# A change to a kernel

A Trainium2 kernel in raw Bass. Each change is traced through the code before it is run; then its result is given, and at the end why.

## The inputs

From the reference program:

~~~python
D_MODEL = 1024
BATCH = 1
SEQ = 512
DEPTH = 2
CTX_LEN = 256
GRID_W = 64
N_EVEN = (DEPTH + 1) // 2
N_ODD = DEPTH // 2
N_MOD = 9
D_FF = 2816
NORM_EPS = 1e-6
NEG_INF = -1e30
ROPE_BASE = 10000.0
NA_HEADS = 8
NA_HD = 64
NA_WIN_H = 8
NA_WIN_W = 16
NA_QB_W = 16
NA_KB_W = NA_QB_W + NA_WIN_W
NA_PROJ = 3 * NA_HEADS * NA_HD
DN_HEADS = 4
DN_DK = 128
DN_DV = 128
DN_CONV = 5
DN_CHUNK = 64
DN_QKV = DN_HEADS * (2 * DN_DK + DN_DV)
DN_PROJ = DN_QKV + DN_HEADS * DN_DV + 4 * DN_HEADS
EVEN_PROJ = NA_PROJ + DN_PROJ
EVEN_MIX_W = NA_HEADS * NA_HD + DN_HEADS * DN_DV
SWA_HEADS = 16
SWA_KV_HEADS = 4
SWA_HD = 64
SWA_WINDOW = 128
SWA_BLOCK = 128
ODD_PROJ = (SWA_HEADS + 2 * SWA_KV_HEADS) * SWA_HD
ODD_MIX_W = SWA_HEADS * SWA_HD
kernel_name = "hybrid_na_deltanet_swa_prefix_dit"
_drawn_inputs = setup_inputs
def setup_inputs(seed: int = 0) -> dict:
    key = jax.random.key(seed)
    ks = jax.random.split(key, 20)
    f32 = jnp.float32
    def nrm(k, shape, fan_in, gain=1.0):
        return jax.random.normal(k, shape, f32) * (gain * fan_in ** -0.5)
    dt = jnp.exp(jax.random.uniform(ks[14], (N_EVEN, 2, DN_HEADS), f32, math.log(1e-3), math.log(1e-1)))
    return {
        "x": jax.random.normal(ks[0], (BATCH, SEQ, D_MODEL), f32),
        "c": jax.random.normal(ks[1], (BATCH, D_MODEL), f32),
        "ctx": jax.random.normal(ks[2], (BATCH, CTX_LEN, D_MODEL), f32),
        "c_ctx": jax.random.normal(ks[3], (D_MODEL,), f32),
        "ada_w": nrm(ks[4], (DEPTH, D_MODEL, N_MOD * D_MODEL), D_MODEL, 0.5),
        "ada_b": 0.02 * jax.random.normal(ks[5], (DEPTH, N_MOD * D_MODEL), f32),
        "norm_g": 1.0 + 0.02 * jax.random.normal(ks[6], (DEPTH, 3, D_MODEL), f32),
        "ffn_w_up": nrm(ks[7], (DEPTH, 2, D_MODEL, 2 * D_FF), D_MODEL),
        "ffn_w_down": nrm(ks[8], (DEPTH, 2, D_FF, D_MODEL), D_FF),
        "even_w_in": nrm(ks[9], (N_EVEN, D_MODEL, EVEN_PROJ), D_MODEL),
        "even_w_out": nrm(ks[10], (N_EVEN, EVEN_MIX_W, D_MODEL), EVEN_MIX_W),
        "na_rpb": 0.1 * jax.random.normal(ks[11], (N_EVEN, NA_HEADS, 2 * NA_WIN_H - 1, 2 * NA_WIN_W - 1), f32),
        "dn_conv_w": nrm(ks[12], (N_EVEN, DN_CONV, DN_QKV), DN_CONV),
        "dn_a_log": jnp.log(jax.random.uniform(ks[13], (N_EVEN, 2, DN_HEADS), f32, 1.0, 16.0)),
        "dn_dt_bias": dt + jnp.log(-jnp.expm1(-dt)),
        "dn_norm_w": 1.0 + 0.02 * jax.random.normal(ks[15], (N_EVEN, DN_DV), f32),
        "odd_w_in": nrm(ks[16], (N_ODD, D_MODEL, ODD_PROJ), D_MODEL),
        "odd_w_out": nrm(ks[17], (N_ODD, ODD_MIX_W, D_MODEL), ODD_MIX_W),
        "swa_sink": jax.random.normal(ks[18], (N_ODD, SWA_HEADS), f32),
        "final_norm_g": 1.0 + 0.02 * jax.random.normal(ks[19], (D_MODEL,), f32),
    }
def setup_inputs(seed=0):
    import zlib
    import numpy as np
    out = dict(_drawn_inputs(seed))
    spreads = {}
    factors = {'norm_g': 7.243,
     'na_rpb': 23.609,
     'dn_norm_w': 8.0,
     'swa_sink': 8.0,
     'final_norm_g': 8.127}
    for name, (base, spread) in spreads.items():
        noise = np.random.default_rng([zlib.crc32(name.encode()), seed]).standard_normal(out[name].shape)
        drawn = base * np.exp(spread * noise) if base else spread * noise
        out[name] = __import__('jax').numpy.asarray(drawn.astype(out[name].dtype))
    for name, factor in factors.items():
        out[name] = (out[name] * factor).astype(out[name].dtype)
    return out
~~~

## The kernel

This version passes the check below. Parts that the changes do not touch are left out, as marked.

~~~python
import numpy as np
import concourse.bass as bass
from concourse import mybir
from contextlib import ExitStack
D = 1024
T_LAT, T_CTX = 512, 256
T = T_LAT + T_CTX
P = 128
KD = D // P
DEPTH = 2
N_MOD = 9
D_FF = 2816
# ... lines 13 to 16 left out
NA_HEADS, DN_HEADS, SWA_HEADS, SWA_KV = 8, 4, 16, 4
HD = 64
GRID_W, ROWS = 64, T_LAT // 64
NA_PROJ = 3 * NA_HEADS * HD
# ... lines 21 to 28 left out
NEG = -1e30
# ... lines 30 to 38 left out
def ffn_products(layer, f):
    items = []
    j = 0
    for part, n in enumerate(PARTS):
# ... lines 43 to 47 left out
def insert_before(items, match, extra):
    at = next(i for i, x in enumerate(items) if x[:len(match)] == match)
# ... lines 50 to 52 left out
def ada_plan(items):
    plan = {}
    def over(chosen, chunks):
        for c, chunk in enumerate(chunks):
            plan.setdefault(chosen[len(chosen) * c // len(chunks)], []).append(chunk)
    at = [i for i, x in enumerate(items) if x[0] in ("gate", "up", "down") and x[1:3] == (0, 0)][FUSED:]
    n = next(k for k, i in enumerate(at) if items[i][0] == "down")
    over(at[:n], ada_chunks(0, [2]))
    over(at[n:-2], ada_chunks(0, range(3, N_MOD)))
    over([i for i, x in enumerate(items) if x[0] in ("gate", "up", "down") and x[1:3] == (0, 1)][:-2],
# ... lines 63 to 70 left out
    if mixers:
        s += odd_products()
    s += late(5, ffn_products(1, 1)) + [("norm", 6)]
    return s
SCAN = [[4, 5, 0, 1, 2, 3], [5, 4, 3, 2, 1, 0]]
STEPS = T // P
LEVELS = 7
# ... lines 78 to 84 stand in the diff
        late = units[k - PT_LAG:k - PT_LAG + 1] if k >= PT_LAG else []
        items += [("PT", u) for u in late]
        items += [("S", u) for u in units[k:k + 1]]
        items += [("O", u) for u in late]
    return items
def group_of(u):
    return u // 4 if u < 24 else 6 + (u - 24) // 2
def first_of_group(u):
    return u % (4 if u < 24 else 2) == 0
def last_of_group(u):
    return u % (4 if u < 24 else 2) == (3 if u < 24 else 1)
def even_products():
    s = [("proj", 0, w, i) for w in ("dq", "dk", "dv") for i in range(4)] + [("proj", 0, "ab", 0)]
    s = s[:1] + [("norm", 1)] + s[1:]
    s += [("proj", 0, "z", 0), ("abt",)] + [("proj", 0, "z", i) for i in range(1, 4)]
# ... lines 100 to 123 stand in the diff
    s = []
    order = [("proj", 1, w, i) for w, n in (("k", 2), ("q", 8)) for i in range(n)]
    for i, x in enumerate(order):
        s.append(x)
        if i == 0:
            s.append(("norm", 4))
        else:
            s.append(("rope", i - 1))
        if i == 1:
            s += [("proj", 1, "v", 0), ("proj", 1, "v", 1)]
# ... lines 134 to 137 left out
def weight_slots(items):
    out = []
    for x in items:
        if x[0] in ("gate", "up", "out", "proj"):
            out.append((x, KD, 16 if x[2] == "ab" else P))
        elif x[0] == "down":
            out.append((x, PARTS[x[3]], P))
    return out
def build(nc, a, out, items):
# ... lines 147 to 149 left out
    slot_of = {x: n for n, (x, _, _) in enumerate(slots)}
    slot_at = np.concatenate([[0], np.cumsum([P * k * w for _, k, w in slots])]).tolist()
    number = {x: i for i, x in enumerate(items)}
    plan = ada_plan(items)
    ada_order = ada_chunks(0, [0]) + [c for i in sorted(plan) for c in plan[i]]
    ada_no = {c: n for n, c in enumerate(ada_order)}
    term_no = {c[:2]: n for n, c in enumerate([c for c in ada_order[ADA_FIRST:] if c[2] == KD - 1])}
    on_dve = lambda n: 2 * n
    norm_no = {x: i for i, x in enumerate([x for x in items if x[0] == "norm"])}
    glu_no = {x[1:]: i for i, x in enumerate([x for x in items if x[0] == "up"])}
    no = {kind: {x: i for i, x in enumerate([x for x in items if x[0] == kind])} for kind in {x[0] for x in items}}
    conv_no = {x: i for i, x in enumerate([x for x in items if x[0] == "proj" and x[2] in ("dq", "dk", "dv")])}
    stage_no = {x: i for i, x in enumerate([x for x in items if x[0] == "proj" and x[2] in ("z", "nq", "nk", "nv")])}
    odd_no = {x: i for i, x in enumerate([x for x in items if x[0] == "proj" and x[1] == 1])}
    pt_act_no = {x: i + 1 for i, x in enumerate([x for x in items if x[0] == "PT" and not 16 <= x[1] < 24])}
    proj_order = [x for x in items if x[0] == "proj" and x[1] == 0]
    res_no = {x: i for i, x in enumerate([x for x in items if x[0] in RESIDUAL])}
    squares = {}
    residuals = []
    for x in items:
        if x[0] in RESIDUAL:
            residuals.append(x)
# ... lines 172 to 184 left out
    with ExitStack() as ctx:
        def sb(name, shape, dt=f32):
            return ctx.enter_context(nc.sbuf_tensor(name, shape, dt))
        def sem(name):
            return ctx.enter_context(nc.semaphore(name))
# ... lines 190 to 200 left out
        ident = sb("ident", [P, P])
        eps = sb("eps", [P, 1])
        rows = sb("rows", [P, 40])
# ... lines 204 to 233 left out
        o_acc = db("o_acc", [P, STEPS, 4 * P])
        masks = db("masks", [P, 4 + 2 * LEVELS, P])
        cacc = [db(f"cacc{i}", [P, T]) for i in range(2)]
        n_small = STEPS * 8
        ab, decay, beta, gc, eg, nbe, kdec, egl = (db(n, [P, STEPS, 16 if n == "ab" else 8])
                                               for n in ("ab", "g", "beta", "gc", "eg", "nbe", "kdec", "egl"))
        sp_a, sp_e, ea = db("sp_a", [P, STEPS, 8]), db("sp_e", [P, STEPS, 8]), db("ea", [P, 8])
# ... lines 241 to 244 left out
        nv = vb("nv", [P, 4, T])
# ... lines 246 to 254 left out
        sw_k, sw_vt = ob("sw_k", [P, 2, T]), ob("sw_vt", [P, STEPS, 2 * P])
# ... lines 256 to 266 left out
        dE, dEM, dEQ, dA, dAT, dQS = ([wb(f"{n}{i}", [P, 4, P]) for i in range(4)] for n in ("dE", "dEM", "dEQ", "dA", "dAT", "dQS"))
        guard.close()
        dX, dY, dN, dQK = dEM, dE, dA, dEQ
# ... lines 270 to 272 left out
        o_square = [rstd[:, 1 + P * hd:1 + P * hd + P] for hd in range(4)]
        l2_flat = o_acc[:, :, :].rearrange("p t c -> p (t c)")
        l2_sq = [l2_flat[:, T * i:T * i + T] for i in range(2)]
        l2_root, l2_inverse = l2_flat[:, 2 * T:3 * T], l2_flat[:, 3 * T:4 * T]
        m8 = ada_w[2][:, 0:6 * P].rearrange("p (b r c k) -> p b r c k", b=3, r=ROWS, c=4)
        bias_raw = [ada_w[i][:, 0:4 * P].rearrange("p (a r c k) -> p a r c k", a=2, r=ROWS, c=4) for i in range(2)]
        bias_out = [ada_w[i][:, 4 * P:8 * P] for i in range(2)]
# ... lines 280 to 285 stand in the diff
        bias_hbm = nc.dram_tensor("bias_hbm", (3, NA_HEADS, ROWS, 16, ROWS, 32), f32, kind="Internal").ap()
        psum = ctx.enter_context(nc.psum_tensor("psum", [P, 4096], f32))
        x_loaded, c_loaded, const_loaded = [sem(f"x_loaded{i}") for i in range(KD)], sem("c_loaded"), sem("const_loaded")
        c_cols_loaded, terms_loaded = sem("c_cols_loaded"), sem("terms_loaded")
        scale_loaded = [sem(f"scale_loaded{i}") for i in range(KD)]
        c_cols_ready, scale_one_set, start_gain, start_shift = (sem(n) for n in
            "c_cols_ready scale_one_set start_gain start_shift".split())
        start_product_done = sem("start_product_done")
        raw_loaded = [sem(f"raw_loaded{i}") for i in range(RAW_SLOTS)]
        start_loaded = [sem(f"start_loaded{i}") for i in range(ADA_FIRST)]
        ada_loaded = [sem(f"ada_loaded{i}") for i in range(ADA_BUFS)]
        ada_summed = sem("ada_summed")
        ada_biased = sem("ada_biased")
        hi_split, lo_split = sem("hi_split"), sem("lo_split")
        product_done = sem("product_done")
        sc_ready, eps_set = sem("sc_ready"), sem("eps_set")
        mod_ready = sem("mod_ready")
        squared, sq_summed, std_ready, rstd_ready = sem("squared"), sem("sq_summed"), sem("std_ready"), sem("rstd_ready")
        silu_done, glu_done, a_hi, a_lo = sem("silu_done"), sem("glu_done"), sem("a_hi"), sem("a_lo")
        h_updated = sem("h_updated")
        late_hi, late_lo, shift_hi, shift_lo = sem("late_hi"), sem("late_lo"), sem("shift_hi"), sem("shift_lo")
        ones_set, scaled, conv_biased, ab_biased = sem("ones_set"), sem("scaled"), sem("conv_biased"), sem("ab_biased")
        (conv_centre, conv_tap, convolved, staged, l2_squared, l2_std, l2_inv, l2_done, ab_read, gate_chain, gates_ready,
         cum_read, cum_scaled) = (sem(n) for n in
            "conv_centre conv_tap convolved staged l2_squared l2_std l2_inv l2_done ab_read gate_chain gates_ready cum_read cum_scaled".split())
        (dif_done, decay_ready, em_ready, eq_ready, lmat_done, a_ready, at_ready, qk_ready, x1_ready, y1_ready, n_ready, y_ready,
         x_ready, vb_ready, kd_ready, r_ready, qs_ready, vn_ready, s_ready, o_part, o_ready) = (sem("dn_" + n) for n in
            "dif_done decay_ready em_ready eq_ready lmat_done a_ready at_ready qk_ready x1_ready y1_ready n_ready y_ready x_ready vb_ready kd_ready r_ready qs_ready vn_ready s_ready o_part o_ready".split())
# ... lines 314 to 319 stand in the diff
        rpb_loaded, rpb_scaled, rpb_stored, bias_masked, bias_zeroed = (sem(n) for n in
            "rpb_loaded rpb_scaled rpb_stored bias_masked bias_zeroed".split())
        raw_bias_loaded = [sem(f"raw_bias_loaded{i}") for i in range(2)]
        bias_stored = [sem(f"bias_stored{i}") for i in range(2)]
        sink_scaled, sink_set, wmask_loaded = sem("sink_scaled"), sem("sink_set"), sem("wmask_loaded")
        (max_done, neg_max, exp_done, p0_normed, p1_normed, pt_act, pt_dve, inv_done, y_hi, y_lo, v_read, odd_read, rope_mul,
         rope_done) = (sem("at_" + n) for n in
            "max_done neg_max exp_done p0_normed p1_normed pt_act pt_dve inv_done y_hi y_lo v_read odd_read rope_mul rope_done".split())
        abs_done = sem("dn_abs_done")
        spilled_by = [sem(f"spilled_by{i}") for i in range(2)]
        out_ready, out_stored = sem("out_ready"), [sem(f"out_stored{i}") for i in range(2)]
        def work(x):
            return 2 * (x[1] % 2) + x[2]
        def group(x):
            return 2 * x[1] + x[2]
        def released(x):
            kind = x[0]
            n = no[kind][x] + 1
            if x in scaled_no:
                return [(scaled, scaled_no[x] + 1)]
            if kind == "start":
                return [(start_gain, KD)]
            if kind in RESIDUAL:
                return [(h_updated, res_no[x] + 1)]
            if kind == "dnV" and x[1] == LAST:
                return [(vb_ready, n)]
            if kind == "dnK":
                return [(r_ready, group(x) - 1), (qs_ready, group(x) - 1)]
            if kind == "S":
                return [(max_done, 2 * x[1] + 2)]
            if kind == "O":
                return [(y_lo, group_of(x[1]) + 1)]
            if kind == "PT":
# ... lines 353 to 358 stand in the diff
                      "cum": cum_read, "dnA": lmat_done, "dnN": n_ready, "dnY": y_ready, "dnX": x_ready, "dnV": kd_ready,
                      "dnU": vn_ready, "dnO": o_ready, "dny": dny_read, "vt": v_read, "rope": rope_done, "abt": ab_read}[kind], n)]
        place, turn = {}, 0
# ... lines 362 to 368 stand in the diff
                place[x] = (4 + 2 * x[2], 1 if kind == "dnU" or x[:2] == ("dnO", LAST) else 2)
            elif kind == "dny":
                place[x] = (5 + 2 * (DNY.index(x[1]) % 2), 1)
            elif x[:2] == ("vt", 0):
                place[x] = (2 - 2 * (x[2] % 2), 2)
            elif kind == "S":
                place[x] = (0, 4) if x[1] >= 24 else (2 * (x[1] % 2), 2)
            elif kind == "PT":
                place[x] = (4, 3 if x[1] >= 24 else 2 if x[1] < 16 else 1)
            elif kind == "O":
                place[x] = (7 if x[1] >= 24 else 6 + group_of(x[1]) % 2, 1)
            elif kind in ("vt", "start"):
                place[x] = (6 if kind == "start" else 4, 2)
            else:
                place[x] = (2 * (turn % 4), 2)
                turn += x != ("norm", 0)
        tenants, before = {}, {}
        for x in items:
            banks = range(place[x][0], sum(place[x]))
            before[x] = list(dict.fromkeys(tenants[b] for b in banks if b in tenants))
            if x[0] == "O":
                mine = [y for y in before[x] if y[0] == "O" and (y[1] < 24) == (x[1] < 24)]
                if mine:
                    before[x] = [("O", 4 * group_of(x[1]) - 5)] if x[1] < 24 else [("O", 24 + 2 * (group_of(x[1]) - 6) - 3)]
                    before[x] = [y for y in before[x] if first_of_group(x[1]) and y in number and (y[1] < 24) == (x[1] < 24)]
                x = next(("O", u) for u in range(x[1], 56) if last_of_group(u))
            tenants.update({b: x for b in banks})
        def banks_of(x):
            return psum[:, 512 * place[x][0]:512 * sum(place[x])]
        def start_bank(k):
            return banks_of(("start",))[:, 512 * (k % 2):512 * (k % 2) + 2]
        def segs_of(x):
# ... lines 401 to 404 left out
            return [LAT] if x[:2] == ("out", 1) or x[:3] == ("proj", 1, "q") else [LAT, CTX]
        def x_before(*match):
            at = next(i for i, x in enumerate(items) if x[:len(match)] == match)
# ... lines 408 to 469 left out
        def scores(x, a_):
            pair = banks_of(x)
# ... lines 472 to 502 left out
        def per_head(t, tile, d):
            return t[:, tile, 4 * d:4 * d + 4].unsqueeze(2).to_broadcast([P, 4, P])
# ... lines 505 to 523 left out
        U, STRICT, LEVEL = [0, 1], [2, 3], [4, 4 + LEVELS]
        def pair4(pair, half):
            return pair[:, 512 * half:512 * half + 512].rearrange("p (h s) -> p h s", s=P)
        block = ctx.enter_context(nc.Block())
        @block.sync
        def _(sp):
# ... lines 530 to 547 left out
            for dst, src in ((mean_w, "mean_w"), (ones_w, "ones_w"), (ident, "ident"), (dn_w, "dn_w")):
                sp.dma_start(dst[:, :], a[src]).then_inc(const_loaded, 16)
            sp.dma_start(rows[:, :], a["rows"].to_broadcast([P, 40])).then_inc(const_loaded, 16)
# ... lines 551 to 563 left out
                o, i = divmod(n, 4)
                sp.dma_start(ada_w[n % 2][:, 0:4 * P].rearrange("p (a k) -> p a k", a=2),
                             bias_hbm[o, 2 * i:2 * i + 2].rearrange("h r c a k -> (r c) h (a k)")).then_inc(raw_bias_loaded[n % 2], 16)
            def store_bias(n):
                o, i = divmod(n, 4)
                sp.wait_ge(bias_masked, n + 1)
                sp.dma_start(bias_final[o, i], bias_out[n % 2]).then_inc(bias_stored[n % 2], 16)
# ... lines 571 to 576 stand in the diff
                for w in range(2):
                    sp.dma_start(nqk[:, w, :, cols], scratch[4 + 4 * w:8 + 4 * w, :, cols].rearrange("k p t -> p k t")) \
                        .then_inc(nqk_loaded, 16)
            asked = [ADA_FIRST]
            def load_ada(last):
                upto = ADA_FIRST + sum(len(plan[i]) for i in plan if i <= last)
                for n in range(asked[0], upto):
# ... lines 584 to 586 left out
            for x in items:
                load_ada(number[x] if x[0] == "norm" and norm_no[x] else number[x] - ADA_LAG)
                if x in slot_of:
                    load_raw(slot_of[x] + (RAW_LEAD if x[0] == "proj" and x[1] == 0 else 0))
                if x[0] in ("gate", "up") and x[1:3] == (0, 0) and "dnA" in no:
# ... lines 592 to 597 left out
                    elif windows and x[5] >= 10:
                        if x[5] == 10 and x[0] == "gate":
                            sp.wait_ge(table_made, 16 * 16)
                        for wnd in windows[:8]:
                            window(*wnd)
                        windows = windows[8:]
# ... lines 604 to 609 stand in the diff
                    for q in range(len(zt)):
                        load_z(q)
                if x == ("dnO", LAST - 1, 1):
                    sp.wait_ge(product_done, number[("dnK", LAST - 1, 1)] + 1)
                    for cols in (slice(P, 3 * P), slice(4 * P, 6 * P)):
                        load_nv(cols)
                        load_nqk(cols)
                if x == ("dnV", LAST, 1):
                    sp.wait_ge(product_done, number[x] + 1)
                    for cols in (slice(0, P), slice(3 * P, 4 * P)):
                        load_nv(cols)
                if x == ("dnK", LAST, 1):
                    sp.wait_ge(product_done, number[x] + 1)
                    for cols in (slice(0, P), slice(3 * P, 4 * P)):
                        load_nqk(cols)
                    for q in range(len(zt), STEPS):
                        sp.wait_ge(dny_read, q - len(zt) + 1)
                        load_z(q)
                if x[0] == "proj" and x[1] == 0:
                    k = proj_order.index(x) - 12
                    if k == 0:
                        sp.wait_ge(bias_made, 16 * 3 * ROWS * NA_HEADS)
                        sp.wait_ge(ada_summed, on_dve(ADA_FIRST + sum(len(c) for i, c in plan.items() if i < number[x])))
# ... lines 633 to 646 left out
                if x == ("proj", 1, "k", 0):
                    sp.wait_ge(h_updated, res_no[x_before("proj", 1)] + 1)
# ... lines 649 to 659 left out
        def _(pool):
# ... lines 661 to 664 left out
            def split_up_to(n_slots):
                while done[0] < min(n_slots, len(slots)):
# ... lines 667 to 670 left out
                    nc.gpsimd.tensor_tensor(wl[n % SPLIT_SLOTS][:, 0:k * w], raw[n % RAW_SLOTS][:, 0:k * w],
                                            wh[n % SPLIT_SLOTS][:, 0:k * w].bitcast(f32), ALU.subtract).then_inc(lo_split, 1)
# ... lines 673 to 676 left out
            for x in items:
# ... lines 678 to 682 left out
                if x[0] == "dnA":
# ... lines 684 to 687 left out
                    nc.gpsimd.tensor_tensor(dEM[b][:, :, :], dE[b][:, :, :], over_heads(STRICT[d]), ALU.mult).then_inc(em_ready, 1)
                    nc.gpsimd.tensor_tensor(dEQ[b][:, :, :], dE[b][:, :, :], over_heads(U[d]), ALU.mult).then_inc(eq_ready, 1)
# ... lines 690 to 715 left out
                if x[0] == "S":
                    u = x[1]
                    if u >= 24:
# ... lines 719 to 725 left out
                        nc.gpsimd.tensor_copy(prob_o[u % PROBS][:, :, 0:1], sink8[:, 2 * t:2 * t + 2].unsqueeze(2)).then_inc(sink_set, 1)
# ... lines 727 to 731 left out
        def _(act):
            done = [0]
            def split_up_to(n_slots):
                while done[0] < min(n_slots, len(slots)):
# ... lines 736 to 738 left out
                    if n >= SPLIT_SLOTS:
                        act.wait_ge(product_done, number[slots[n - SPLIT_SLOTS][0]] + 1)
# ... lines 741 to 762 left out
            def y_high(x):
                u = x[1]
                act.wait_ge(product_done, number[x] + 1)
# ... lines 766 to 865 left out
            def gates():
# ... lines 867 to 872 left out
                nc.scalar.activation(ea[:, :], rows[:, 0:8], ACT.Exp).then_inc(gate_chain, 1)
                nc.scalar.activation(beta[:, :, :], ab[:, :, 8:16], ACT.Sigmoid).then_inc(gate_chain, 1)
            act.dma_start(c_cols[:, :, :], a["c_cols"]).then_inc(c_cols_loaded, 16)
            act.dma_start(cb[:, :, :].rearrange("p v k -> p (v k)"), a["cs"].to_broadcast([P, 2 * D])).then_inc(c_loaded, 16)
# ... lines 877 to 891 left out
            for x in items:
# ... lines 893 to 910 left out
                elif x[0] == "l2":
# ... lines 912 to 915 left out
                    nc.scalar.activation(l2_root, banks_of(x)[:, 0:T], ACT.Sqrt, bias=eps[:, :]).then_inc(l2_std, 1)
                elif x[0] == "cum":
# ... lines 918 to 921 left out
                    act.wait_ge(cum_scaled, 2)
                    nc.scalar.activation(kdec[:, :, :], kdec[:, :, :], ACT.Exp).then_inc(cum_scaled, 1)
                elif x[0] == "dnA":
                    d, n, b = x[2], group(x), work(x)
                    act.wait_ge(dif_done, n + 1)
                    nc.scalar.activation(dE[b][:, :, :], dE[b][:, :, :], ACT.Abs).then_inc(abs_done, 1)
                    act.wait_ge(abs_done, n + 1)
                    nc.scalar.activation(dE[b][:, :, :], dE[b][:, :, :], ACT.Exp, scale=-1.0).then_inc(decay_ready, 1)
                elif x[0] == "dnT":
                    act.wait_ge(product_done, i + 1)
                    nc.scalar.activation(dAT[work(x)][:, :, :], pair4(banks_of(x), 0), ACT.Copy).then_inc(at_ready, 1)
                elif x[0] == "dnY":
                    act.wait_ge(product_done, i + 1)
                    nc.scalar.activation(dY[work(x)][:, :, :], pair4(banks_of(x), 0), ACT.Copy).then_inc(y_ready, 1)
# ... lines 936 to 942 left out
                elif x[0] == "dnU":
                    act.wait_ge(product_done, i + 1)
                    nc.scalar.activation(dVn[work(x)][:, :, :], pair4(banks_of(x), 0), ACT.Copy).then_inc(vn_ready, 1)
                elif x[0] == "vt":
                    act.wait_ge(product_done, i + 1)
                    if x[1] == 0:
                        g = x[2]
                        act.wait_ge(o_ready, 2 * STEPS)
                        tiles = slice(2 * g, min(2 * g + 2, V_TILES))
                        w = 512 * (tiles.stop - tiles.start)
                        nc.scalar.activation(v_tile[:, tiles, :].rearrange("p c f -> p (c f)"), banks_of(x)[:, 0:w], ACT.Copy).then_inc(v_read, 1)
                    else:
                        nc.scalar.activation(sw_vt[:, 3 * x[2]:3 * x[2] + 3, :].rearrange("p c f -> p (c f)"),
                                             banks_of(x)[:, 0:6 * P], ACT.Copy).then_inc(v_read, 1)
# ... lines 957 to 982 left out
                if x[0] in ("proj", "l2") and l2_after(x) is not None:
                    j = l2_after(x)
                    act.wait_ge(convolved, 12)
                    if j >= 2:
                        act.wait_ge(product_done, number[l2_items[j - 2]] + 1)
                    nc.scalar.activation(l2_sq[j % 2], dqkv[:, j // 4, j % 4, :], ACT.Square).then_inc(l2_squared, 1)
                if x == ("dnY", LAST, 1, LEVELS - 1):
                    act.wait_ge(o_ready, 2 * LAST)
                    o_roots(0, DNY_EARLY)
                if x == ("dnO", LAST, 1):
                    act.wait_ge(o_ready, 2 * STEPS)
                    o_roots(DNY_EARLY, STEPS)
                if x in dny_split_at:
                    j = dny_split_at[x]
                    act.wait_ge(product_done, number[("dnO", LAST, 1)] + 1)
# ... lines 998 to 1006 left out
        def _(dve):
# ... lines 1008 to 1035 left out
            def scale_product(x):
                dve.wait_ge(product_done, number[x] + 1)
                if x[0] == "up" and glu_no[x[1:]] >= 2:
                    dve.wait_ge(a_lo, glu_no[x[1:]] - 1)
                if x[0] == "proj" and late_proj[x[1]].index(x) >= 2:
# ... lines 1041 to 1043 left out
                    elif y[2] == "ab":
                        dve.wait_ge(product_done, number[("abt",)] + 1)
# ... lines 1046 to 1076 left out
            def conv_taps(c):
# ... lines 1078 to 1080 left out
                for n, j in enumerate((0, 1, 3, 4)):
# ... lines 1082 to 1084 left out
                    for (lo, hi), t, _ in pieces(proj_order[c]):
                        first, last = lo - min(sh, 0), hi - max(sh, 0)
# ... lines 1087 to 1098 left out
            def split_low(n):
                _, k, w = slots[n]
                dve.wait_ge(hi_split, n + 1)
                nc.vector.tensor_tensor(wl[n % SPLIT_SLOTS][:, 0:k * w], raw[n % RAW_SLOTS][:, 0:k * w],
                                        wh[n % SPLIT_SLOTS][:, 0:k * w].bitcast(f32), ALU.subtract).then_inc(lo_split, 1)
# ... lines 1104 to 1112 left out
            def o_norms(group, first, last):
                dve.wait_ge(o_std, group + 1)
                nc.vector.reciprocal(oss[:, first:last, :], oss[:, first:last, :]).then_inc(o_inv, 1)
                dve.wait_ge(o_inv, group + 1)
                for j in range(first, last):
                    oa = o_acc[:, DNY[j], :].rearrange("p (h e) -> p h e", e=P)
                    nc.vector.tensor_tensor(oa, oa, oss[:, j, :].unsqueeze(2).to_broadcast([P, 4, P]), ALU.mult).then_inc(o_normed, 1)
            def a_matrix(x):
                d, n, tile, b = x[2], group(x), SCAN[x[2]][x[1]], work(x)
                dve.wait_ge(em_ready, n + 1)
                for hd in range(4):
                    ins = nc.vector.scalar_tensor_tensor(out=dA[b][:, hd, :], in0=pair4(banks_of(x), 1)[:, hd, :],
                                                         scalar=beta[:, tile, 4 * d + hd:4 * d + hd + 1],
                                                         in1=dEM[b][:, hd, :], op0=ALU.mult, op1=ALU.mult)
                ins.then_inc(lmat_done, 1)
                dve.wait_ge(lmat_done, n + 1)
                nc.vector.tensor_tensor(dA[b][:, :, :], dA[b][:, :, :], ident[:, :].unsqueeze(1).to_broadcast([P, 4, P]),
                                        ALU.add).then_inc(a_ready, 1)
# ... lines 1131 to 1182 left out
            for x in items:
                i = number[x]
# ... lines 1185 to 1202 left out
                elif x in scaled_no:
                    if x not in put_off:
                        finish_product(x)
                    if x == ("proj", 0, "nv", 1):
                        gates()
                elif x[0] == "abt":
                    dve.wait_ge(product_done, i + 1)
                    nc.vector.tensor_tensor(ab[:, :, :], banks_of(x)[:, 0:96].rearrange("p (t c) -> p t c", c=16),
                                            rows[:, 8:24].unsqueeze(1).to_broadcast([P, STEPS, 16]), ALU.add).then_inc(ab_read, 1)
# ... lines 1212 to 1220 left out
                                                   op0=ALU.mult, op1=ALU.mult).then_inc(l2_done, 1)
                elif x[0] == "cum":
                    dve.wait_ge(cum_read, 1)
                    cols = lambda b: banks_of(x)[:, b:b + 48].rearrange("p (t c) -> p t c", c=8)
                    nc.vector.tensor_copy(gc[:, :, :], cols(0)).then_inc(cum_scaled, 1)
                    dve.wait_ge(cum_scaled, 1)
# ... lines 1227 to 1240 stand in the diff
                    dve.wait_ge(eq_ready, n + 1)
                    nc.vector.tensor_tensor(dQK[b][:, :, :], pair4(banks_of(x), 1), dEQ[b][:, :, :], ALU.mult).then_inc(qk_ready, 1)
                elif x[0] == "dnN":
                    d, k, b = x[2], x[3], work(x)
                    dve.wait_ge(product_done, i + 1)
                    nc.vector.tensor_tensor(dN[b][:, :, :], pair4(banks_of(x), 0), over_heads(LEVEL[d] + k), ALU.mult).then_inc(n_ready, 1)
                elif x[0] == "dnX":
                    dve.wait_ge(product_done, i + 1)
                    nc.vector.tensor_copy(dX[work(x)][:, :, :], pair4(banks_of(x), 0)).then_inc(x_ready, 1)
                elif x[0] == "dnV":
                    d, tile, b = x[2], SCAN[x[2]][x[1]], work(x)
                    dve.wait_ge(product_done, i + 1)
                    nc.vector.tensor_tensor(dVb[b][:, :, :], pair4(banks_of(x), 0), per_head(beta, tile, d), ALU.mult).then_inc(vb_ready, 1)
                    if x[1] < LAST:
                        dve.wait_ge(cum_scaled, 3)
                        nc.vector.tensor_tensor(dKd[b][:, :, :], pair4(banks_of(x), 1), per_head(kdec, tile, d),
                                                ALU.mult).then_inc(kd_ready, 1)
                elif x[0] == "dnK":
                    d, tile, n, b = x[2], SCAN[x[2]][x[1]], group(x), work(x)
# ... lines 1260 to 1262 left out
                    for hd in range(4):
                        ins = nc.vector.scalar_tensor_tensor(out=dVb[b][:, hd, :], in0=pair4(banks_of(x), 0)[:, hd, :],
# ... lines 1265 to 1267 left out
                elif x[0] == "dnO":
                    d, st, tile, n, b = x[2], x[1], SCAN[x[2]][x[1]], group(x), work(x)
                    oa = o_acc[:, tile, :].rearrange("p (h e) -> p h e", e=P)
                    pair = banks_of(x)
                    first = SCAN[1 - d].index(tile) > st or (SCAN[1 - d].index(tile) == st and d == 0)
                    dve.wait_ge(product_done, i + 1)
                    if st == 0:
                        dve.wait_ge(spilled_by[d], 16 * 8)
                        nc.vector.tensor_copy(dS[d][:, :, :], pair4(pair, 1)).then_inc(s_ready, 1)
                        nc.vector.tensor_copy(oa, pair4(pair, 0)).then_inc(o_ready, 1)
                        continue
                    if st < LAST:
                        dve.wait_ge(s_ready, n)
                        for hd in range(4):
                            s_h = dS[d][:, hd, :]
                            ins = nc.vector.scalar_tensor_tensor(out=s_h, in0=s_h, scalar=egl[:, tile, 4 * d + hd:4 * d + hd + 1],
                                                                 in1=pair4(pair, 1)[:, hd, :], op0=ALU.mult, op1=ALU.add)
                        ins.then_inc(s_ready, 1)
                    dve.wait_ge(qs_ready, n - 1)
                    if first:
                        nc.vector.tensor_tensor(oa, pair4(pair, 0), dQS[b][:, :, :], ALU.add).then_inc(o_ready, 1)
                    else:
                        dve.wait_ge(o_ready, n)
                        nc.vector.tensor_tensor(oa, oa, dQS[b][:, :, :], ALU.add).then_inc(o_part, 1)
                        dve.wait_ge(o_part, o_part_no[x] + 1)
                        nc.vector.tensor_tensor(oa, pair4(pair, 0), oa, ALU.add).then_inc(o_ready, 1)
# ... lines 1294 to 1300 left out
                elif x[0] == "rope":
# ... lines 1302 to 1307 left out
                    nc.vector.tensor_tensor(dst, banks_of(x)[:, 0:T_LAT], rope_s[:, :], ALU.mult).then_inc(rope_mul, 1)
# ... lines 1309 to 1311 left out
                elif x[0] == "S":
# ... lines 1313 to 1320 left out
                    if u == 24:
                        dve.wait_ge(wmask_loaded, 48)
                        nc.vector.tensor_scalar(sink8[:, :], rows[:, 24:40], float(HD) ** 0.5, None, ALU.mult).then_inc(sink_scaled, 1)
# ... lines 1324 to 1331 left out
                elif x[0] == "PT":
# ... lines 1333 to 1335 left out
                    nc.vector.tensor_copy(probT(u)[:, 0:n, :], banks_of(x)[:, 0:n * P].rearrange("p (c q) -> p c q", q=P)) \
# ... lines 1337 to 1339 left out
                elif x[0] == "O" and last_of_group(x[1]):
# ... lines 1341 to 1344 left out
                    for k in range(dst.shape[1]):
                        ins = nc.vector.tensor_tensor(dst[:, k], src[:, k], hi[:, k].bitcast(f32), ALU.subtract)
                    ins.then_inc(y_lo, 1)
                elif x[0] in RESIDUAL:
# ... lines 1349 to 1353 left out
                    for v, (lo, hi) in enumerate(segs_of(x)):
                        ins = nc.vector.scalar_tensor_tensor(out=h[:, k, lo:hi], in0=banks_of(x)[:, lo:hi],
                                                             scalar=mod[:, x[1], gate_term(x), k, v:v + 1],
                                                             in1=h[:, k, lo:hi], op0=ALU.mult, op1=ALU.add)
                    ins.then_inc(h_updated, 1)
                    if x in squares:
                        m, q = squares[x]
                        if q:
                            add_square(m, q - 1)
                        if norm_items[m][1] in late_no:
# ... lines 1364 to 1371 stand in the diff
                    o_norms(1, DNY_EARLY, STEPS)
                if x in dny_split_at:
                    j = dny_split_at[x]
                    dve.wait_ge(dny_hi, j + 1)
                    nc.vector.tensor_tensor(ul[:, 4:8, u_tile(DNY[j])], y_tile(DNY[j]), uh[:, 4:8, u_tile(DNY[j])].bitcast(f32),
                                            ALU.subtract).then_inc(dny_lo, 1)
# ... lines 1378 to 1382 left out
        def _(pe):
            def dense_step(x, k, xh, xl):
                n, pair = slot_of[x], banks_of(x)
                K, w = slots[n][1:]
                for wt, xt, first, last in ((wh, xh, k == 0, False), (wh, xl, False, False), (wl, xh, False, k == K - 1)):
                    for lo, hi, cols in moving(x):
                        ins = nc.tensor.matmul(pair[0:w, lo:hi], wt[n % SPLIT_SLOTS][:, k * w:(k + 1) * w],
                                               xt[:, k, cols], start=first, stop=last)
# ... lines 1391 to 1412 left out
            for x in items:
                i = number[x]
                pair = banks_of(x)
# ... lines 1416 to 1436 left out
                elif x[0] == "norm":
# ... lines 1438 to 1440 left out
                    for lo, hi in segs_of(x):
                        ins = nc.tensor.matmul(pair[:, lo:hi], mean_w[:, :], sumsq[:, lo:hi], start=True, stop=True)
                    ins.then_inc(product_done, 1)
                elif x[0] == "abt":
                    pe.wait_ge(ab_biased, 1)
                    t_ab = out_tile(("proj", 0, "ab", 0))
                    for t in range(STEPS):
                        ins = nc.tensor.transpose(pair[:, 16 * t:16 * t + 16], t_ab[0:16, u_cols(P * t, P * t + P)], ident[0:16, 0:16])
                    ins.then_inc(product_done, 1)
                elif x in slot_of:
                    m = u_source(x)
                    ready = None
                    if x[0] in ("gate", "up", "proj") and fresh_norm[0] != m:
# ... lines 1454 to 1456 left out
                    if x[0] == "down" and x[4] == 0:
                        first = glu_no[next(y for y in items if y[0] == "up" and y[1:4] == x[1:4])[1:]]
                        ready = lambda k: pe.wait_ge(a_lo, first + k + 1)
                    if x[0] == "out" and x[2] == 0:
                        pe.wait_ge(y_lo, 6 if x[1] == 0 else 22)
                        pe.wait_ge(dny_lo, STEPS)
                    src = a_of(x) if x[0] == "down" else u_of(x)
                    dense(x, *src, ready=ready).then_inc(product_done, 1)
                elif x[0] == "l2":
                    j = no["l2"][x]
                    pe.wait_ge(l2_squared, j + 1)
                    for lo, hi in (LAT, CTX):
                        ins = nc.tensor.matmul(pair[:, lo:hi], ones_w[:, :], l2_sq[j % 2][:, lo:hi], start=True, stop=True)
                    ins.then_inc(product_done, 1)
                elif x[0] == "cum":
                    pe.wait_ge(gates_ready, 1)
                    pe.wait_ge(masks_loaded, 16)
                    cols = lambda b: pair[:, b:b + 48].rearrange("p (t c) -> p t c", c=8)
                    for d in range(2):
                        nc.tensor.matmul(cols(0)[:, :, 4 * d:4 * d + 4], masks[:, U[d], :], decay[:, :, 4 * d:4 * d + 4],
# ... lines 1477 to 1489 stand in the diff
                    for hd in range(4):
                        ins = nc.tensor.matmul(pair4(pair, 1)[:, hd, :], kT[:, hd, :], kT[:, hd, :], start=True, stop=True)
                    ins.then_inc(product_done, 1)
                elif x[0] == "dnT":
                    d, tile, b = x[2], SCAN[x[2]][x[1]], work(x)
                    for hd in range(4):
                        nc.tensor.matmul(pair4(pair, 1)[:, hd, :], dqkv[:, 1, hd, P * tile:P * tile + P],
                                         dqkv[:, 0, hd, P * tile:P * tile + P], start=True, stop=True)
                    pe.wait_ge(a_ready, group(x) + 1)
                    for hd in range(4):
                        ins = nc.tensor.transpose(pair4(pair, 0)[:, hd, :], dA[b][:, hd, :], ident[:, :])
                    ins.then_inc(product_done, 1)
                elif x[0] == "dnN":
                    d, k, n, b = x[2], x[3], group(x), work(x)
# ... lines 1504 to 1506 left out
                    else:
                        pe.wait_ge(x_ready, no["dnX"][("dnX", x[1], d, k - 1)] + 1)
                    for hd in range(4):
                        ins = nc.tensor.matmul(pair4(pair, 0)[:, hd, :], dAT[b][:, hd, :], dX[b][:, hd, :], start=True, stop=True)
                    ins.then_inc(product_done, 1)
                elif x[0] == "dnY":
                    d, k, n, b = x[2], x[3], group(x), work(x)
                    pe.wait_ge(n_ready, no["dnN"][("dnN",) + x[1:]] + 1)
                    if k == 1:
                        pe.wait_ge(y1_ready, n + 1)
                    for hd in range(4):
                        ins = nc.tensor.matmul(pair4(pair, 0)[:, hd, :], dN[b][:, hd, :], dY[b][:, hd, :], start=True, stop=True)
                    ins.then_inc(product_done, 1)
                elif x[0] == "dnX":
                    b = work(x)
                    pe.wait_ge(y_ready, no["dnY"][("dnY",) + x[1:]] + 1)
                    for hd in range(4):
                        ins = nc.tensor.transpose(pair4(pair, 0)[:, hd, :], dY[b][:, hd, :], ident[:, :])
                    ins.then_inc(product_done, 1)
                elif x[0] == "dnV":
                    tile = SCAN[x[2]][x[1]]
                    for w, half in ((2, 0), (1, 1))[:1 if x[1] == LAST else 2]:
                        for hd in range(4):
                            ins = nc.tensor.transpose(pair4(pair, half)[:, hd, :], dqkv[:, w, hd, P * tile:P * tile + P], ident[:, :])
                    ins.then_inc(product_done, 1)
                elif x[0] == "dnK":
                    d, tile, n, b = x[2], SCAN[x[2]][x[1]], group(x), work(x)
                    pe.wait_ge(s_ready, n - 1)
                    for w, half in ((1, 0), (0, 1)):
                        for hd in range(4):
                            ins = nc.tensor.matmul(pair4(pair, half)[:, hd, :], dqkv[:, w, hd, P * tile:P * tile + P],
                                                   dS[d][:, hd, :], start=True, stop=True)
                    ins.then_inc(product_done, 1)
                elif x[0] == "dnU":
# ... lines 1541 to 1544 left out
                    pe.wait_ge(y_ready, no["dnY"][("dnY", x[1], d, LEVELS - 1)] + 1)
# ... lines 1546 to 1565 left out
                elif x[0] == "vt":
                    if x[1] == 0:
                        pe.wait_ge(nv_loaded, 16 * 4)
                        for m in range(2 * x[2], min(2 * x[2] + 2, V_TILES)):
                            first = 64 * m if m < 7 else T_LAT + P * (m - 7)
# ... lines 1571 to 1573 left out
                    else:
                        pe.wait_ge(odd_read, odd_no[("proj", 1, "v", 1)] + 1)
# ... lines 1576 to 1633 left out
def mixer_weight(x, inputs):
    if x[0] == "proj" and x[1] == 0:
        w, i = inputs["even_w_in"][0], x[3]
        first = {"nq": 0, "nk": 512, "nv": 1024, "dq": NA_PROJ, "dk": NA_PROJ + 512, "dv": NA_PROJ + 1024,
                 "z": NA_PROJ + DN_QKV, "ab": NA_PROJ + DN_QKV + DN_HEADS * P}[x[2]]
        return w[:, first + P * i:first + (16 if x[2] == "ab" else P * i + P)]
    if x[0] == "proj":
# ... lines 1641 to 1643 left out
        first = SWA_HEADS * HD + (0 if x[2] == "k" else SWA_KV * HD)
# ... lines 1645 to 1650 left out
def constants():
# ... lines 1652 to 1657 left out
    for jb in (0, 1, 3):
# ... lines 1659 to 1662 left out
        m8.append(np.tile(np.where(ok, 0.0, NEG * HD ** 0.5), (ROWS, ROWS)))
# ... lines 1664 to 1711 left out
~~~

## The check

Each version is built for the chip and then run in the instruction-level simulator with its race detector on. The run must end, and the outputs must be finite and agree with the reference within bounds. A version can fail by a data race, a semaphore race, a deadlock, NaN or inf, wrong values, a read of memory that it has not written, or a refusal by the build. The simulator fills memory that was never written with NaN and refuses most reads of bytes that still belong to an earlier tile. The race detector takes semaphore waits and drains, with what follows from them, as order. Queue order serves between TensorE's matmuls and transposes, except in the row-tile case below; on another engine it does not order a compute instruction's write after an earlier compute instruction's read, whatever the distance. It also counts as data races, when nothing orders them, two engines on one PSUM bank and 32-partition quadrant, reads included; two matmuls from different row tiles of one tiling mode into one bank and quadrant; and two Pool instructions in which different Q7 cores both read or both write the same 16 partitions, the cores being counted from each operand's start partition. A wait on an engine's compute instruction covers its earlier compute instructions. Most reads of SBUF or PSUM bytes last written under another tensor's name are refused, padding included.

## Change 1, to the kernel above

~~~diff
--- before.py
+++ after.py
@@ -78,7 +78,6 @@
 LAST = STEPS - 1
 DNY = [4, 5, 1, 2, 0, 3]
 DNY_EARLY = 4
-LAST_STEP_AT, NEXT_STEP_AT = (1, 2, 3, 4), (6, 7, 11, 13)
 def attention_products(units):
     items = []
     for k in range(len(units) + PT_LAG):
@@ -100,24 +99,24 @@
     norms = [("l2", w, i) for w in ("dq", "dk") for i in range(4)]
     for i, x in enumerate([("proj", 0, w, i) for w in ("nq", "nk", "nv") for i in range(4)]):
         s += [x] + norms[i:i + 1] + ([("cum",)] if x == ("proj", 0, "nv", 2) else [])
+    s += [("rows",)]
     both = lambda kind, *r: [(kind, r[0], d, *r[1:]) for d in range(2)]
-    def step(st):
-        levels = [both("dnN", st, 1), both("dnY", st, 1), both("dnX", st, 1)]
-        for k in range(2, LEVELS):
-            levels += [both("dnN", st, k), both("dnY", st, k)] + ([both("dnX", st, k)] if k < LEVELS - 1 else [])
-        beside = {i: [] for i in range(len(levels))}
-        if st:
-            for i, x in zip(LAST_STEP_AT, both("dnU", st - 1) + both("dnO", st - 1)):
-                beside[i].append(x)
-        if st < LAST:
-            for i, x in zip(NEXT_STEP_AT, both("dnA", st + 1) + both("dnT", st + 1)):
-                beside[i].append(x)
-        return sum((g + beside[i] for i, g in enumerate(levels)), both("dnK", st - 1) if st > 1 else [])
-    s += both("dnA", 0) + both("dnT", 0)
-    for st in range(STEPS):
-        s += step(st) + both("dnV", st)
+    def step(st, scan):
+        gaps = [both("dnT", st)]
+        for k in range(1, LEVELS):
+            gaps += [both("dnN", st, k), both("dnY", st, k)] + ([both("dnX", st, k)] if k < LEVELS - 1 else [])
+        out = both("dnA", st) + scan[:2]
+        scan = scan[2:]
+        for i, g in enumerate(gaps):
+            out += g
+            out += scan[len(scan) * i // 9:len(scan) * (i + 1) // 9] if i < 9 else []
+        return out
+    s += step(0, [])
+    for st in range(LAST):
+        s += both("dnV", st)
+        s += step(st + 1, (both("dnK", st) if st else []) + both("dnU", st) + both("dnO", st))
     dny = [("dny", t) for t in DNY]
-    s += both("dnK", LAST) + both("dnU", LAST) + dny[0:2] + both("dnO", LAST) + dny[2:DNY_EARLY]
+    s += both("dnV", LAST) + both("dnK", LAST) + both("dnU", LAST) + dny[0:2] + both("dnO", LAST) + dny[2:DNY_EARLY]
     s += [("vt", 0, g) for g in range(5)] + dny[DNY_EARLY:] + attention_products(list(range(24)))
     return s + [("out", 0, i) for i in range(KD)]
 def odd_products():
@@ -280,6 +279,8 @@
         bias = [ada_w[i][:, :].rearrange("p (a k) -> p a k", a=2) for i in range(3)]
         wmask = [ada_w[i][:, 0:w] for i, w in enumerate((4 * P, 5 * P, 4 * P))]
         scratch = nc.dram_tensor("spill", (16, P, T), f32, kind="Internal").ap()
+        gc_rows = dQS[0][:, 0, :]
+        rows_hbm = nc.dram_tensor("rows_hbm", (STEPS * 8, P), f32, kind="Internal").ap()
         toeplitz = nc.dram_tensor("toeplitz", (16, NA_HEADS, 15, 48), f32, kind="Internal").ap()
         rpb8 = nc.dram_tensor("rpb8", (NA_HEADS, 15, 63), f32, kind="Internal").ap()
         bias_final = nc.dram_tensor("bias_final", (3, 4, P, 4 * P), f32, kind="Internal").ap()
@@ -314,6 +315,7 @@
         (o_summed, o_std, o_inv, o_normed, dny_read, dny_hi, dny_lo) = (sem("dn_" + n) for n in
             "o_summed o_std o_inv o_normed y_read y_hi y_lo".split())
         z_loaded = [sem(f"z_loaded{j}") for j in range(len(zt))]
+        rows_ready, rows_stored, rows_loaded = sem("rows_ready"), sem("rows_stored"), [sem(f"rows_loaded{d}") for d in range(2)]
         masks_loaded, table_made, bias_made, nv_loaded, nqk_loaded, m8_loaded, rope_loaded = (sem(n) for n in
             "masks_loaded table_made bias_made nv_loaded nqk_loaded m8_loaded rope_loaded".split())
         bias_loaded = [sem(f"bias_loaded{i}") for i in range(3)]
@@ -353,6 +355,8 @@
                 return [(pt_dve, n)] + ([(pt_act, pt_act_no[x])] if x in pt_act_no else [])
             if kind == "cum":
                 return [(cum_read, 2)]
+            if kind == "rows":
+                return [(rows_ready, 1)]
             if kind == "dnT":
                 return [(at_ready, n), (qk_ready, n)]
             return [({"norm": std_ready, "l2": l2_std,
@@ -362,7 +366,7 @@
         for x in items:
             kind = x[0]
             if kind in ("dnA", "dnT"):
-                place[x] = (4 + 2 * x[2], 2)
+                place[x] = (2 * x[2], 2)
             elif kind in ("dnN", "dnX", "dnY"):
                 place[x] = (2 * x[2] + (kind == "dnY"), 1)
             elif kind in ("dnV", "dnK", "dnU", "dnO"):
@@ -571,6 +575,10 @@
             def load_z(j):
                 sp.dma_start(zt[j % len(zt)].rearrange("p (k q) -> p k q", q=P),
                              scratch[0:4, :, P * DNY[j]:P * DNY[j] + P].rearrange("k p q -> p k q")).then_inc(z_loaded[j % len(zt)], 16)
+            def load_rows(st, d):
+                first = 8 * SCAN[d][st] + 4 * d
+                sp.dma_start(dE[2 * (st % 2) + d][:, :, :], rows_hbm[first:first + 4, :].unsqueeze(0).to_broadcast([P, 4, P])) \
+                    .then_inc(rows_loaded[d], 16)
             def load_nv(cols):
                 sp.dma_start(nv[:, :, cols], scratch[12:16, :, cols].rearrange("k p t -> p k t")).then_inc(nv_loaded, 16)
             def load_nqk(cols):
@@ -604,6 +612,16 @@
                 if x == ("proj", 0, "dq", 0):
                     sp.wait_ge(h_updated, KD * len(PARTS))
                     sp.dma_start(masks[:, :, :], a["masks"]).then_inc(masks_loaded, 16)
+                if x == ("rows",):
+                    sp.wait_ge(rows_ready, 1)
+                    sp.dma_start(rows_hbm, gc_rows[0:STEPS * 8, :]).then_inc(rows_stored, 16)
+                    sp.wait_ge(rows_stored, 16)
+                    sp.wait_ge(product_done, number[("proj", 0, "nv", 3)] + 1)
+                    for d in range(2):
+                        load_rows(1, d)
+                if x[0] == "dnU" and x[1] + 2 < STEPS:
+                    sp.wait_ge(product_done, number[x] + 1)
+                    load_rows(x[1] + 2, x[2])
                 if x == ("dnV", 0, 0):
                     for half in range(2):
                         sp.wait_ge(spilled_by[half], 16 * 8)
@@ -1227,14 +1245,19 @@
                     nc.vector.tensor_tensor(kdec[:, :, :], cols(48), gc[:, :, :], ALU.subtract).then_inc(cum_scaled, 1)
                     nc.vector.scalar_tensor_tensor(out=nbe[:, :, :], in0=beta[:, :, :], scalar=-1.0, in1=eg[:, :, :],
                                                    op0=ALU.mult, op1=ALU.mult).then_inc(cum_read, 1)
+                elif x[0] == "rows":
+                    dve.wait_ge(product_done, i + 1)
+                    nc.vector.tensor_copy(gc_rows[0:STEPS * 8, :], banks_of(x)[0:STEPS * 8, 0:P]).then_inc(rows_ready, 1)
                 elif x[0] == "dnA":
                     d, n, tile, b = x[2], group(x), SCAN[x[2]][x[1]], work(x)
                     dve.wait_ge(product_done, i + 1)
-                    nc.vector.tensor_tensor(dE[b][:, :, :], pair4(banks_of(x), 0), per_head(gc, tile, d),
-                                            ALU.subtract).then_inc(dif_done, 1)
-                    if n == 1:
+                    if x[1]:
+                        dve.wait_ge(rows_loaded[d], 16 * x[1])
+                    nc.vector.tensor_tensor(dE[b][:, :, :], dE[b][:, :, :] if x[1] else pair4(banks_of(x), 0),
+                                            per_head(gc, tile, d), ALU.subtract).then_inc(dif_done, 1)
+                    if d == 1:
                         for y in range(2):
-                            a_matrix(("dnA", 0, y))
+                            a_matrix(("dnA", x[1], y))
                 elif x[0] == "dnT":
                     d, n, b = x[2], group(x), work(x)
                     dve.wait_ge(product_done, i + 1)
@@ -1364,8 +1387,6 @@
                             late_low(norm_items[m], q)
                         if q == KD - 1:
                             add_square(m, q)
-                if x[0] == "dnX" and x[2] == 1 and x[1] < LAST and x[3] in (3, 4):
-                    a_matrix(("dnA", x[1] + 1, x[3] - 3))
                 if x == ("dnK", LAST, 1):
                     o_norms(0, 0, DNY_EARLY)
                 if x == ("dnO", LAST, 1):
@@ -1477,13 +1498,17 @@
                                          start=True, stop=True)
                     nc.tensor.matmul(pair[:, 48:96], ones_w[:, :], decay[:, :, :].rearrange("p t c -> p (t c)"),
                                      start=True, stop=True).then_inc(product_done, 1)
+                elif x[0] == "rows":
+                    pe.wait_ge(cum_scaled, 1)
+                    nc.tensor.transpose(pair[0:STEPS * 8, 0:P], gc[:, :, :].rearrange("p t c -> p (t c)"), ident[:, :]) \
+                        .then_inc(product_done, 1)
                 elif x[0] == "dnA":
                     d, tile, b = x[2], SCAN[x[2]][x[1]], work(x)
                     if x[1] == 0:
                         pe.wait_ge(l2_done, 8)
                         pe.wait_ge(cum_read, 2)
                     kT = dqkv[:, 1, :, P * tile:P * tile + P]
-                    for hd in range(4):
+                    for hd in range(0 if x[1] else 4):
                         c = 4 * d + hd
                         nc.tensor.matmul(pair4(pair, 0)[:, hd, :], decay[:, tile, c:c + 1].to_broadcast([P, P]), masks[:, U[d], :],
                                          start=True, stop=True)
~~~

### Trace

1. Hunks in order.
 - `LAST_STEP_AT, NEXT_STEP_AT` are dropped.
 - `even_products` gains `("rows",)`. Step st+1 now starts with its own dnA pair, then `scan[:2]`, then dnT and the levels, with the rest of the scan spread between them.
 - `gc_rows` is a view of `dQS[0]`; `rows_hbm` is DRAM [48, 128].
 - New semaphores: `rows_ready`, `rows_stored`, `rows_loaded[0..1]`.
 - `released` gains "rows".
 - dnA and dnT move from banks 4+2d to banks 2d, two each.
 - SP gains `load_rows(st, d)`, called at `rows` for st = 1 and at each dnU for st+2.
 - DVE: a copy into `gc_rows`; dnA subtracts in place in `dE` for st > 0; `a_matrix` runs at d == 1 of every step; its calls at dnX are removed.
 - PE: a transpose of `gc`; the decay product of dnA only for st = 0.

2. Are the values right? The old product gave, in every partition p, sum over k of decay[k]·U[k, s], which is gc at s. The transpose of `gc[:, :, :].rearrange("p t c -> p (t c)")` gives row 8t+c, 128 columns. `first = 8 * SCAN[d][st] + 4 * d` picks the four heads of direction d: st=1, d=0 has tile 5, rows 40..43; st=5, d=1 has tile 1, rows 12..15. The broadcast to [P, 4, P] puts gc[s] in all partitions, and `per_head(gc, tile, d)` is subtracted as before. The meaning is unchanged.

3. Operands. The transpose reads [128, 48] fp32 against the 128×128 identity and writes 48 partitions of PSUM, 128 columns, inside one bank. DVE evacuates it to SBUF, and DMA touches only SBUF and DRAM. `pe.wait_ge(cum_scaled, 1)` follows `tensor_copy(gc...)`, whose increment is the first on that semaphore; the next DVE one is behind `dve.wait_ge(cum_scaled, 1)`. Only partitions 0..47 of `gc_rows` are written, and `gc_rows[0:STEPS * 8, :]` reads just those.

4. Does the later use of `dQS[0]` collide with the store? Its ordinary use belongs to dnK of an even step with d=0, first st=2. The store ends in `rows_stored`, SP waits 16, then issues `load_rows(1, 0)`, which DVE awaits before dnA(1,0); dnK(2,0) is far behind that. Ordered. `rows_hbm` is likewise stored before every load of it.

5. Banks. dnA(st,0) takes 0-1 and dnA(st,1) takes 2-3, following dnN/dnY/dnX in the same banks; `before` collects those tenants and `released` supplies the waits. dnT takes the banks of dnA, and dnA's release is `lmat_done`. dnV, dnK, dnU and dnO remain in 4-7. Closed by the tenants table.

6. Could the new order hang? DVE at dnA(st,1) waits `em_ready` for both directions; Pool gets there through `decay_ready` from ACT, and ACT through `dif_done`, already issued by DVE in both dnA items. PE has issued both dnA before dnT, which waits `a_ready`. For the last step, the four-item scan U, U, O, O falls at gaps 2, 4, 6, 8 (4·3//9=1, 4·5//9=2, 4·7//9=3, 4·9//9=4), before dnY at level 6 where ACT waits `o_ready` 2·LAST. No cycle in the printed lines.

7. Is the DMA write of `dE[b]` safe? `dY = dE`. `load_rows(st+2, d)` writes buffer 2·(st%2)+d after `product_done` of dnU(st, d), the last PE reader of that `dY`; dnU itself waits `y_ready` at level LEVELS-1. Pool's reads of `dE` are covered through `a_ready` and `qk_ready`, which dnT and the release of dnT make PE wait for. The new bytes are read only after `rows_loaded`. No data race here.

8. `rows_loaded[d]` is one semaphore for five loads. DVE waits 16·st for dnA(st, d). Can load st+1 already be counting while DVE still waits for load st? Take a middle trip, st=3: load 4 is issued after dnU(2, d), which sits in step 3 at gap 2 or 4, behind dnT(3, ·). dnT waits `a_ready`, which comes after the DVE subtraction of step 3, hence after `rows_loaded[d]` ≥ 48 was met. Ordered. The last trip, load 5 after dnU(3, d) in step 4, is the same.

9. First trip. `step(1, (both("dnK", 0) if 0 else []) + both("dnU", 0) + both("dnO", 0))`: there is no dnK for st=0, so `scan[:2]` is dnU(0,0), dnU(0,1). The items are dnA(1,0), dnA(1,1), dnU(0,0), dnU(0,1), dnT(1,0)... So dnU(0, d) stands before dnT(1), not after it.

10. What could still order it? PE's dnA(1, d) waits for the former tenants of banks 0-3 and never for `rows_loaded`; that wait is on DVE only. dnU(0, d) waits `y_ready` of step 0, and its bank tenant dnV(0, d) gives `kd_ready`, which DVE signals in dnV(0), before dnA(1). The other waits of dnU are in left-out lines; its inputs are step-0 data, all made before dnA(1) on DVE.

11. Hence SP can pass `sp.wait_ge(product_done, number[x] + 1)` for dnU(0,0) and issue `load_rows(2, 0)` while `load_rows(1, 0)` is in flight and DVE stands at `dve.wait_ge(rows_loaded[0], 16)`. SP itself never waits on `rows_loaded`; its block at dnV(0,0) waits `spilled_by`. Same for d=1.

12. Does the shared SP queue settle it? The Trainium skill's page on DMA bandwidth and descriptors states the opposite: completion is not FIFO per issuing engine, and two DMAs in flight on one semaphore can meet a wait before the earlier has fully landed. So 16 can be made of increments from both loads, and DVE would read `dE[2]` partly unfilled.

13. Weighing. Values, banks, buffer reuse and progress close. What remains is the wait for 16 on `rows_loaded[d]` in step 1, which increments of load 2 can meet, with no path ordering them in the printed lines. Steps 2 to 5 are ordered by dnT. The unprinted waits of dnU are the only reservation. The expected first failure is a semaphore race on `rows_loaded`.

Verdict before the run: it fails with a semaphore race (chance of passing: 13 in 100).

### Result

The version failed with a semaphore race.

~~~text
SemaphoreRace: SP (I-661) increments semaphore 212:rows_loaded0 from 16 to 32 and is not ordered after DVE (I-7033)'s wait for it >= 16, which can be met by SP (I-652) (incremented it to 16) and also by this update: on hardware the wait may pass after either.
~~~

## Trying a fix

Steps 9 to 11 found this fault. SP I-652 is `load_rows(1, 0)`, whose completion takes `rows_loaded0` to 16; SP I-661 is `load_rows(2, 0)`, taking it to 32; DVE I-7033 is the wait for 16 in dnA(1, 0). Direction 1 shares it.

~~~diff
--- before.py
+++ after.py
@@ -622,4 +622,5 @@
                 if x[0] == "dnU" and x[1] + 2 < STEPS:
                     sp.wait_ge(product_done, number[x] + 1)
+                    sp.wait_ge(rows_loaded[x[2]], 16 * (x[1] + 1))
                     load_rows(x[1] + 2, x[2])
                 if x == ("dnV", 0, 0):
~~~

SP now holds load st+2 until loads 1 to st+1 of that direction have fully landed, so its increments follow every one that an earlier DVE wait counts. Both directions and all trips are covered. The awaited loads are already issued and need nothing further from DVE, so no cycle arises. No semaphore is added, which matters, as of the 256 on the core some are reserved. The remaining risk is a fault of the reordered steps, or of left-out lines, that this race hid. Chance of passing: 84 in 100.

The patched version passed the check.

The pass confirms the added SP wait in the simulator; the patched version was not run on a chip. It cures the fault: load st+2 is issued only after load st+1 of its direction has landed, for both values of d. It gives up the overlap of load 2 with load 1 in each direction, and later SP work stands behind that wait. Load 3 and later were already ordered behind `dnT`.

## Why change 1 failed

For a wait for at least a count, an uncounted increment is safe if it follows the wait or the increments that the wait counted; load 2 followed neither. Before the change no DMA wrote the rows that the subtraction of dnA reads: PE made them in PSUM and DVE waited for `product_done`. The Trainium skill's DMA page reports stale partitions on trn2 from such sharing; a chip could read `dE[2]` partly unfilled; not run.

The trace in hindsight. The verdict was right. Step 9 decided it by running the first trip; steps 11 and 12 carried it to the shared semaphore, and the counts of step 8 hold. One example is false: step 2 gives st=5, d=1 tile 1 and rows 12..15, but `SCAN[1][5]` is 0, so the rows are 4..7 (tile 1 is st=4); the formula for `first` and the verdict do not change. Step 10 rested on left-out waits of dnU; the message settles that none of them orders the pair for d=0. That direction 1 shares the fault is inferred from the same code; the message names `rows_loaded0` alone. The patched version, with one added wait, bears out the closings on values, banks and progress in steps 2 to 7 in the simulator, that one example apart.

To carry over. When several DMAs count up one semaphore and a wait counts only some of them, check for the first trip too that each load that it does not count is issued only after the counted ones have landed or the consumer has passed its wait for them; a loop whose first step has fewer items can lose that order.
